# A change to a kernel

A Trainium2 kernel in Tile. Each change is traced through the code before it is run; then its result is given, and at the end why.

## The inputs

From the reference program:

~~~python
D_MODEL = 1024
BATCH = 1
SEQ = 512
DEPTH = 2
N_A = DEPTH // 2
N_B = DEPTH - N_A
CONV_W = 3
HEAD_DIM = 64
N_HEADS = D_MODEL // HEAD_DIM
N_KV_HEADS = 4
GROUP = N_HEADS // N_KV_HEADS
WINDOW = 128
BLOCK = 128
ROT_DIM = HEAD_DIM // 4
ROPE_THETA = 500000.0
D_FF = ((8 * D_MODEL // 3 + 255) // 256) * 256
EPS = 1e-6
NEG = -1e30
kernel_name = "yoco_shortconv_swa_sink_hybrid"
_drawn_inputs = setup_inputs
def setup_inputs(seed: int = 0) -> dict:
    key = jax.random.key(seed)
    ks = jax.random.split(key, 24)
    f32 = jnp.float32
    D, F = D_MODEL, D_FF
    QD = N_HEADS * HEAD_DIM
    KVD = N_KV_HEADS * HEAD_DIM
    def nrm(k, shape, fan_in):
        return jax.random.normal(k, shape, f32) * (fan_in ** -0.5)
    def gain(k, shape):
        return 1.0 + 0.05 * jax.random.normal(k, shape, f32)
    return {
        "x": jax.random.normal(ks[0], (BATCH, SEQ, D), f32),
        "a_pre_norm": gain(ks[1], (N_A, D)),
        "a_w_in": nrm(ks[2], (N_A, D, 3 * D), D),
        "a_conv_w": nrm(ks[3], (N_A, CONV_W, D), CONV_W),
        "a_w_out": nrm(ks[4], (N_A, D, D), D),
        "a_post_norm": gain(ks[5], (N_A, D)),
        "ffn_pre_norm": gain(ks[6], (DEPTH, D)),
        "ffn_w_gate_up": nrm(ks[7], (DEPTH, D, 2 * F), D),
        "ffn_w_down": nrm(ks[8], (DEPTH, F, D), F),
        "ffn_post_norm": gain(ks[9], (DEPTH, D)),
        "kv_norm": gain(ks[10], (D,)),
        "w_kv": nrm(ks[11], (D, 2 * KVD), D),
        "b_pre_norm": gain(ks[12], (N_B, D)),
        "b_w_q": nrm(ks[13], (N_B, D, QD), D),
        "b_sinks": 0.5 * jax.random.normal(ks[14], (N_B, N_HEADS), f32),
        "b_w_o": nrm(ks[15], (N_B, QD, D), QD),
        "b_post_norm": gain(ks[16], (N_B, D)),
    }
def setup_inputs(seed=0):
    import zlib
    import numpy as np
    out = dict(_drawn_inputs(seed))
    spreads = {}
    factors = {'b_sinks': 5.944}
    for name, (base, spread) in spreads.items():
        noise = np.random.default_rng([zlib.crc32(name.encode()), seed]).standard_normal(out[name].shape)
        drawn = base * np.exp(spread * noise) if base else spread * noise
        out[name] = __import__('jax').numpy.asarray(drawn.astype(out[name].dtype))
    for name, factor in factors.items():
        out[name] = (out[name] * factor).astype(out[name].dtype)
    return out
~~~

## The kernel

This version passes the check below.

~~~python
from contextlib import ExitStack
import numpy as np
import concourse.bass as bass
import concourse.tile as tile
from concourse import mybir
from concourse._compat import with_exitstack
from concourse.masks import make_identity
F32 = mybir.dt.float32
F32R = mybir.dt.float32r
AF = mybir.ActivationFunctionType
ALU = mybir.AluOpType
PSUM = bass.MemoryType.PSUM
P = 128
D = 1024
S = 512
KT = D // P
F = 2816
NF = F // P
ROUNDS = [(0, 6), (6, 14), (14, 22)]
TAIL = 4
LEAD = 2
ORDER = (
    "S0 N1- M0 T0 O- P0 Q0 g0 L0 T1 R- P1 E00 L1 E01 K Q1 Z0 W0 T2 P2 L2 S1 z0 M1 T3 W1 P3 H- L3 W2 G N0 Q2 g1 E10 E11 Q3 Z1 W3 z1"
)
STEP = {
    "S": "scores", "M": "maxima", "E": "exponents", "N": "normalise", "T": "turn", "P": "high",
    "L": "low", "W": "weigh", "O": "out", "Q": "project", "R": "rotate", "H": "split",
    "G": "weights", "g": "weights", "Z": "project", "z": "out",
}
HALVES = [(0, 256), (256, 512)]
HALVES_LAST = HALVES
HD = 64
NH = 16
NKV = 4
NB = 4
EPS = 1e-6
G_APRE, G_APOST, G_KV, G_BPRE, G_BPOST = 0, 8, 16, 24, 32
G_FPRE = (40, 48)
G_FPOST = (56, 64)
G_CONV = 72
N_GAIN = 96
@with_exitstack
def yoco_kernel(
    ctx: ExitStack,
    tc: tile.TileContext,
    xT: bass.AP,
    gains: bass.AP,
    sinks: bass.AP,
    tables: bass.AP,
    w_in: bass.AP,
    w_out: bass.AP,
    w_gu: bass.AP,
    w_dn: bass.AP,
    w_k: bass.AP,
    w_v: bass.AP,
    w_q: bass.AP,
    w_o: bass.AP,
    outT: bass.AP,
):
    nc = tc.nc
    E = mybir.EngineType
    const = ctx.enter_context(tc.tile_pool(name="const", bufs=1))
    big = ctx.enter_context(tc.tile_pool(name="big", bufs=45))
    rows_mix = ctx.enter_context(tc.tile_pool(name="rows_mix", bufs=8))
    wraw = ctx.enter_context(tc.tile_pool(name="wraw", bufs=3))
    wsp = ctx.enter_context(tc.tile_pool(name="wsp", bufs=7))
    sqs = ctx.enter_context(tc.tile_pool(name="sqs", bufs=2))
    small = ctx.enter_context(tc.tile_pool(name="small", bufs=3))
    ps_mm = ctx.enter_context(tc.tile_pool(name="ps_mm", bufs=3, space=PSUM))
    ps_sc = ctx.enter_context(tc.tile_pool(name="ps_sc", bufs=2, space=PSUM))
    ps_pt = ctx.enter_context(tc.tile_pool(name="ps_pt", bufs=2, space=PSUM))
    ps_sm = ctx.enter_context(tc.tile_pool(name="ps_sm", bufs=1, space=PSUM))
    VW = (2 * NKV + 1) * HD
    uid = [0]
    def name(s):
        uid[0] += 1
        return f"{s}_{uid[0]}"
    def slot(s, dt=F32, w=S):
        return big.tile([P, w], dt, tag="slot", name=name(s), padded_shape=[P, S])
    turn = [0]
    def bank(s, pool=None):
        if pool is None:
            pool = (ps_mm, ps_sc, ps_pt, ps_mm, ps_sc, ps_pt, ps_mm)[turn[0] % 7]
            turn[0] += 1
        return pool.tile([P, S], F32, tag="bank", name=name(s))
    def mix_rows(s, dt=F32, w=S):
        return rows_mix.tile([P, w], dt, tag="mix", name=name(s), padded_shape=[P, VW])
    ident = const.tile([P, P], F32, name="ident")
    make_identity(nc, ident)
    ones = const.tile([P, P], F32, name="ones")
    nc.vector.memset(ones, 1.0)
    mhalf = const.tile([P, 4], F32, name="mhalf")
    nc.vector.memset(mhalf, -0.5)
    gt = const.tile([P, N_GAIN], F32, name="gt")
    tb = const.tile([P, 2 * S + 2 * P], F32, name="tb")
    snk = const.tile([P, NH], F32, name="snk")
    nsnk = const.tile([P, NH], F32, name="nsnk")
    def g(col, k):
        return gt[:, col + k : col + k + 1]
    def split_weights(src, n=KT * P, raw=None, cuts=None):
        if raw is None:
            raw = wraw.tile([P, KT * P], F32, tag="raw", name=name("raw"))
            nc.sync.dma_start(raw[:, :n], src)
        hi = wsp.tile([P, KT * P], F32R, tag="whi", name=name("whi"))
        lo = wsp.tile([P, KT * P], F32R, tag="wlo", name=name("wlo"))
        cuts = cuts or [0, n]
        for c0, c1 in zip(cuts, cuts[1:]):
            nc.scalar.activation(hi[:, c0:c1], raw[:, c0:c1], AF.Copy)
            nc.vector.tensor_tensor(
                out=lo[:, c0:c1], in0=raw[:, c0:c1], in1=hi[:, c0:c1].bitcast(F32),
                op=ALU.subtract,
            )
        return hi, lo
    def mm3(out, whi, wlo, xhi, xlo, start, stop, **kw):
        nc.tensor.matmul(out, whi, xlo, start=start, stop=False, **kw)
        nc.tensor.matmul(out, whi, xhi, start=False, stop=False, **kw)
        nc.tensor.matmul(out, wlo, xhi, start=False, stop=stop, **kw)
    def split_gain(h, col, k, hi, lo, c0=0, c1=S):
        nc.scalar.activation(hi[:, c0:c1], h[:, c0:c1], AF.Copy, scale=g(col, k))
        nc.vector.scalar_tensor_tensor(
            out=lo[:, c0:c1], in0=h[:, c0:c1], scalar=g(col, k),
            in1=hi[:, c0:c1].bitcast(F32), op0=ALU.mult, op1=ALU.subtract,
        )
    def add_square(acc, src, k, c0, c1, eng):
        if k == KT - 1 and len(acc) > 1:
            nc.scalar.activation(acc[1][:, c0:c1], src, AF.Square)
            return
        acc = acc[0]
        if k == 0:
            nc.scalar.activation(acc[:, c0:c1], src, AF.Square)
            return
        sq = sqs.tile([P, c1 - c0], F32, tag="sq", name=name("sq"), padded_shape=[P, S])
        nc.scalar.activation(sq, src, AF.Square)
        eng.tensor_tensor(out=acc[:, c0:c1], in0=acc[:, c0:c1], in1=sq, op=ALU.add)
    def token_rstd(accs, c0, c1, rc, pre=None):
        b0, b1 = c0 // P, c1 // P
        pc = ps_sm.tile([P, S], F32, tag="sm", name=name("pc"))
        for b in range(b0, b1):
            for i, a in enumerate(accs):
                nc.tensor.matmul(
                    pc[:, b : b + 1], a[:, b * P : (b + 1) * P], ones[:, 0:1],
                    start=i == 0, stop=i == len(accs) - 1,
                )
        v = small.tile([P, 4], F32, tag="v", name=name("v"))
        if pre is None:
            nc.vector.tensor_scalar(
                out=v[:, b0:b1], in0=pc[:, b0:b1], scalar1=1.0 / D, scalar2=EPS,
                op0=ALU.mult, op1=ALU.add,
            )
        else:
            for b in range(b0, b1):
                nc.vector.tensor_scalar(
                    out=v[:, b : b + 1], in0=pc[:, b : b + 1], scalar1=pre[1][:, b : b + 1],
                    scalar2=EPS, op0=ALU.mult, op1=ALU.add,
                )
        nc.gpsimd.tensor_tensor(
            out=rc[:, b0:b1], in0=v[:, b0:b1], in1=mhalf[:, b0:b1], op=ALU.pow
        )
    def token_rows(rc, c0, c1, pre=None):
        pb = ps_sm.tile([P, S], F32, tag="sm", name=name("pb"))
        for b in range(c0 // P, c1 // P):
            dg = small.tile([P, P], F32, tag="dg", name=name("dg"))
            nc.vector.tensor_scalar(
                out=dg, in0=ident, scalar1=rc[:, b : b + 1],
                scalar2=None if pre is None else pre[0][:, b : b + 1],
                op0=ALU.mult, op1=ALU.bypass if pre is None else ALU.mult,
            )
            nc.tensor.matmul(pb[:, b * P : (b + 1) * P], ones, dg, start=True, stop=True)
        return pb
    hs = [const.tile([P, S], F32, name=f"h{k}") for k in range(KT)]
    first = [wraw.tile([P, KT * P], F32, tag="raw", name=name("raw")) for _ in range(3)]
    nc.sync.dma_start(gt, gains)
    nc.sync.dma_start(hs[0], xT[0])
    nc.sync.dma_start(first[0][:, : 2 * P], w_in[0, 0, :, : 2 * P])
    nc.sync.dma_start(first[1][:, : 2 * P], w_in[0, 1, :, : 2 * P])
    nc.sync.dma_start(hs[1], xT[1])
    nc.sync.dma_start(first[0][:, 2 * P :], w_in[0, 0, :, 2 * P :])
    nc.sync.dma_start(hs[2], xT[2])
    nc.sync.dma_start(first[1][:, 2 * P :], w_in[0, 1, :, 2 * P :])
    for k in range(3, KT):
        nc.sync.dma_start(hs[k], xT[k])
    nc.sync.dma_start(first[2], w_in[0, 2])
    nc.scalar.dma_start(tb, tables)
    nc.scalar.dma_start(snk, sinks.partition_broadcast(P))
    nc.vector.tensor_scalar(out=nsnk, in0=snk, scalar1=-1.0, scalar2=None, op0=ALU.mult)
    ctab, stab = tb[:, 0:S], tb[:, S : 2 * S]
    mask = tb[:, 2 * S : 2 * S + 2 * P]
    class Residual:
        def __init__(self, mix, gpost, gpres, pre=None, halves=HALVES):
            self.mix, self.gpost, self.gpres, self.pre = mix, gpost, gpres, pre
            self.halves = halves
            self.acc = [slot("acc"), slot("acc")]
            self.mix_rc = small.tile([P, 4], F32, tag="mrc", name=name("mrc"))
            self.x = [[None] * KT for _ in gpres]
            if gpres:
                self.acch = slot("acch")
                self.cols = small.tile([P, 4], F32, tag="cols", name=name("cols"))
                self.rows = slot("rrow")
        def split(self, n, k, c0, c1):
            if self.x[n][k] is None:
                self.x[n][k] = (slot("xhi", F32R), slot("xlo", F32R))
            split_gain(hs[k], self.gpres[n], k, *self.x[n][k], c0, c1)
        def sums(self, hf):
            token_rstd(self.acc, *self.halves[hf], self.mix_rc, self.pre)
        def factors(self, hf):
            self.pb = token_rows(self.mix_rc, *self.halves[hf], self.pre)
        def update(self, hf, k0, k1):
            c0, c1 = self.halves[hf]
            for k in range(k0, k1):
                m = self.mix[k]
                nc.vector.tensor_tensor(
                    out=m[:, c0:c1], in0=m[:, c0:c1], in1=self.pb[:, c0:c1], op=ALU.mult
                )
                nc.vector.scalar_tensor_tensor(
                    out=hs[k][:, c0:c1], in0=m[:, c0:c1], scalar=g(self.gpost, k),
                    in1=hs[k][:, c0:c1], op0=ALU.mult, op1=ALU.add,
                )
                if self.gpres:
                    self.split(0, k, c0, c1)
                    add_square([self.acch], hs[k][:, c0:c1], k, c0, c1, nc.gpsimd)
                else:
                    (nc.sync, nc.scalar)[k % 2].dma_start(outT[k, :, c0:c1], hs[k][:, c0:c1])
        def others(self):
            for n in range(1, len(self.gpres)):
                for k in range(KT):
                    self.split(n, k, 0, S)
        def next_sums(self, hf):
            token_rstd([self.acch], *HALVES[hf], self.cols)
        def next_rows(self, hf):
            c0, c1 = HALVES[hf]
            pb = token_rows(self.cols, c0, c1)
            nc.scalar.activation(self.rows[:, c0:c1], pb[:, c0:c1], AF.Copy)
        def step(self, hf, k):
            if (hf, k) == (0, 1):
                self.sums(1)
                self.update(0, 6, 8)
            if (hf, k) == (0, 4):
                self.factors(1)
                self.update(1, 0, 8)
            if (hf, k) == (1, 3):
                self.next_sums(0)
            if (hf, k) == (1, 6):
                self.next_rows(0)
    def project(ps, w, x, halves):
        whi, wlo = w
        for c0, c1 in halves:
            for k in range(KT):
                kk = slice(k * P, (k + 1) * P)
                mm3(ps[:, c0:c1], whi[:, kk], wlo[:, kk], x[k][0][:, c0:c1], x[k][1][:, c0:c1],
                    k == 0, k == KT - 1)
    def project_first(pss, ws, x, then):
        for hf, (c0, c1) in enumerate(HALVES):
            for k in range(KT):
                kk = slice(k * P, (k + 1) * P)
                for ps, (whi, wlo) in zip(pss, ws):
                    mm3(ps[:, c0:c1], whi[:, kk], wlo[:, kk],
                        x[k][0][:, c0:c1], x[k][1][:, c0:c1], k == 0, k == KT - 1)
                then(hf, k)
    FULL = [(0, S)]
    xs = [(slot("xhi", F32R), slot("xlo", F32R)) for _ in range(KT)]
    accx = slot("accx")
    split_gain(hs[0], G_APRE, 0, *xs[0])
    cuts = [0, 2 * P, KT * P]
    ws = [split_weights(None, raw=first[t], cuts=cuts if t < 2 else None) for t in range(3)]
    for k in range(KT):
        if k:
            split_gain(hs[k], G_APRE, k, *xs[k])
    for k in range(KT):
        add_square([accx], hs[k], k, 0, S, nc.gpsimd)
    ys = []
    rows = None
    for f in range(KT):
        if f:
            ws = [split_weights(w_in[f, t]) for t in range(3)]
        pc, pu, pb = bank("pc"), bank("pu"), bank("pb")
        if f == 0:
            for k in range(KT):
                kk = slice(k * P, (k + 1) * P)
                for ps, (whi, wlo) in zip((pc, pu), ws):
                    mm3(ps, whi[:, kk], wlo[:, kk], *xs[k], k == 0, k == KT - 1)
            project(pb, ws[2], xs, FULL)
            rows = slot("rrow")
            cols = small.tile([P, 4], F32, tag="cols", name=name("cols"))
            token_rstd([accx], 0, S, cols)
            pr = token_rows(cols, 0, S)
            nc.scalar.activation(rows, pr, AF.Copy)
        else:
            for ps, w in zip((pc, pu, pb), ws):
                project(ps, w, xs, FULL)
        cr = slot("cr")
        nc.vector.tensor_tensor(out=cr, in0=pc, in1=rows, op=ALU.mult)
        ur = slot("ur")
        nc.vector.tensor_tensor(out=ur, in0=pu, in1=rows, op=ALU.mult)
        cu = slot("cu")
        nc.gpsimd.tensor_tensor(out=cu, in0=cr, in1=ur, op=ALU.mult)
        br = slot("br")
        nc.vector.tensor_tensor(out=br, in0=pb, in1=rows, op=ALU.mult)
        t = slot("t")
        nc.vector.tensor_scalar(
            out=t, in0=cu, scalar1=g(G_CONV, 16 + f), scalar2=None, op0=ALU.mult
        )
        for lag, tap in ((1, 1), (2, 0)):
            nc.vector.scalar_tensor_tensor(
                out=t[:, lag:], in0=cu[:, : S - lag], scalar=g(G_CONV, 8 * tap + f),
                in1=t[:, lag:], op0=ALU.mult, op1=ALU.add,
            )
        y = slot("y")
        nc.gpsimd.tensor_tensor(out=y, in0=t, in1=br, op=ALU.mult)
        hi, lo = slot("yhi", F32R), slot("ylo", F32R)
        nc.scalar.activation(hi, y, AF.Copy)
        nc.vector.tensor_tensor(out=lo, in0=y, in1=hi.bitcast(F32), op=ALU.subtract)
        ys.append((hi, lo))
    def finish(part, load, res, ahead):
        ws = {m: load(m) for m in range(KT - TAIL, KT)}
        ready = []
        with tc.manual_schedule(engines={E.PE}):
            for hf, (c0, c1) in enumerate(res.halves):
                for i, m in enumerate(range(KT - TAIL, KT)):
                    with tc.high_priority():
                        part(m, ws[m], c0, c1, nc.vector)
                    if len(ready) < len(ahead) and (hf == 1 or i > 0):
                        ready.append(ahead[len(ready)]())
                    if hf == 1:
                        if i == 0:
                            res.sums(0)
                        else:
                            if i == 1:
                                res.factors(0)
                            res.update(0, 2 * i - 2, 2 * i)
        return ready
    def mixer_out(wsrc, x, res, ahead, add=False):
        n = len(x)
        mix = res.mix
        def load(m):
            if not add:
                mix[m] = mix_rows("mix")
            return split_weights(wsrc(m), n * P)
        def part(m, w, c0, c1, eng):
            ps = bank("pmix")
            for k in range(n):
                kk = slice(k * P, (k + 1) * P)
                mm3(ps[:, c0:c1], w[0][:, kk], w[1][:, kk], x[k][0][:, c0:c1], x[k][1][:, c0:c1],
                    k == 0, k == n - 1)
            mc = mix[m][:, c0:c1]
            if add:
                nc.vector.tensor_tensor(out=mc, in0=ps[:, c0:c1], in1=mc, op=ALU.add)
                add_square(res.acc, mc, m, c0, c1, eng)
            else:
                nc.vector.tensor_copy(mc, ps[:, c0:c1])
                add_square(res.acc, ps[:, c0:c1], m, c0, c1, eng)
        for m in range(KT - TAIL):
            part(m, load(m), 0, S, nc.gpsimd)
        return finish(part, load, res, ahead)
    def first_weights(l):
        return [lambda f=f, j=j: split_weights(w_gu[l, f, j]) for f in range(2) for j in range(2)]
    res = Residual([None] * KT, G_APOST, [G_FPRE[0]])
    ws = mixer_out(lambda m: w_out[m], ys, res, first_weights(0))
    def ffn(l, before, ws, gpres, ahead):
        xs, rows = before.x[0], before.rows
        mix = [None] * KT
        c2 = small.tile([P, 4], F32, tag="c2", name=name("c2"))
        res = Residual(mix, G_FPOST[l], gpres, (before.cols, c2),
                       HALVES if gpres else HALVES_LAST)
        def gate(pg, pu):
            gr = slot("gr")
            nc.vector.tensor_tensor(out=gr, in0=pg, in1=rows, op=ALU.mult)
            sg = slot("sg")
            nc.scalar.activation(sg, gr, AF.Sigmoid)
            nc.gpsimd.tensor_tensor(out=gr, in0=gr, in1=sg, op=ALU.mult)
            a = slot("a")
            nc.vector.tensor_tensor(out=a, in0=pu, in1=gr, op=ALU.mult)
            hi, lo = slot("ahi", F32R), slot("alo", F32R)
            nc.scalar.activation(hi, a, AF.Copy)
            nc.vector.tensor_tensor(out=lo, in0=a, in1=hi.bitcast(F32), op=ALU.subtract)
            acts.append((hi, lo))
        def weights(f):
            return [split_weights(w_gu[l, f, j]) for j in range(2)]
        for rd, (f0, f1) in enumerate(ROUNDS):
            acts = []
            if rd == 0:
                pss = [bank("pgu") for _ in ws]
                with tc.manual_schedule(engines={E.PE}):
                    project_first(pss, ws, xs, before.step)
                    ws = weights(2)
                    more = [bank("pgu") for _ in ws]
                    for i, (ps, w) in enumerate(zip(more, ws)):
                        project(ps, w, xs, [(0, 256)])
                        if i == 0:
                            before.next_sums(1)
                        project(ps, w, xs, [(256, 512)])
                        if i == 0:
                            before.next_rows(1)
                pss += more
                nc.vector.scalar_tensor_tensor(
                    out=c2, in0=before.cols, scalar=1.0 / D, in1=before.cols,
                    op0=ALU.mult, op1=ALU.mult,
                )
                for i in range(0, len(pss), 2):
                    gate(*pss[i : i + 2])
                f0 = 3
            for f in range(f0, f1):
                pss = []
                for w in weights(f):
                    pss.append(bank("pgu"))
                    project(pss[-1], w, xs, FULL)
                gate(*pss)
            f0 = ROUNDS[rd][0]
            final = rd == len(ROUNDS) - 1
            n = f1 - f0
            def load(m):
                return split_weights(w_dn[l, m, :, f0 * P : f1 * P], n * P)
            def part(m, w, c0, c1, eng):
                ps = bank("pdn")
                for k in range(n):
                    kk = slice(k * P, (k + 1) * P)
                    mm3(ps[:, c0:c1], w[0][:, kk], w[1][:, kk],
                        acts[k][0][:, c0:c1], acts[k][1][:, c0:c1], k == 0, k == n - 1)
                if rd == 0:
                    mix[m] = mix_rows("mix")
                    nc.scalar.activation(mix[m], ps, AF.Copy)
                    return
                mc = mix[m][:, c0:c1]
                nc.vector.tensor_tensor(out=mc, in0=ps[:, c0:c1], in1=mc, op=ALU.add)
                if final:
                    add_square(res.acc, mc, m, c0, c1, eng)
            for m in range(KT - (TAIL if final else 0)):
                part(m, load(m), 0, S, nc.gpsimd)
        return res, finish(part, load, res, ahead)
    def kv_weights(src):
        return lambda: split_weights(src)
    res, ws = ffn(0, res, ws, [G_KV, G_BPRE], [
        kv_weights(w_k[0]), kv_weights(w_k[1]),
        kv_weights(w_v[:, 0 : KT * P]), kv_weights(w_v[:, KT * P :])])
    xkv, xq = res.x
    wk, wv = ws[:2], ws[2:]
    pk = [bank("pk", ps_pt) for _ in range(2)]
    pv2 = [bank("pv", ps_sc) for _ in range(2)]
    pv = [pv2[j // 2][:, (j % 2) * 256 : (j % 2 + 1) * 256] for j in range(NB)]
    def values(j, k):
        w = wv[k // 4]
        kk = slice((k % 4) * 256, (k % 4 + 1) * 256)
        tk = slice(j * P, (j + 1) * P)
        mm3(pv[j], xkv[k][0][:, tk], xkv[k][1][:, tk], w[0][:, kk], w[1][:, kk],
            k == 0, k == KT - 1)
    swap = [(i + 8) % 16 if i < 16 else i for i in range(32)]
    def rope(ps, eng):
        sh = slot("sh")
        nc.vector.stream_shuffle(sh, ps, swap)
        a = slot("ra")
        nc.vector.tensor_tensor(out=a, in0=ps, in1=rcos, op=ALU.mult)
        eng.tensor_tensor(out=sh, in0=sh, in1=rsin, op=ALU.mult)
        eng.tensor_tensor(out=a, in0=a, in1=sh, op=ALU.add)
        return a
    def rope_split(a, eng):
        hi, lo = slot("rhi", F32R), slot("rlo", F32R)
        nc.scalar.activation(hi, a, AF.Copy)
        eng.tensor_tensor(out=lo, in0=a, in1=hi.bitcast(F32), op=ALU.subtract)
        return hi, lo
    class Queries:
        def __init__(self, t):
            self.t = t
            self.ps = None
        def weights(self):
            self.w = split_weights(w_q[self.t])
        def project(self, part):
            if part == 0:
                self.ps = bank("pq", ps_mm)
            whi, wlo = self.w
            for k in (2 * part, 2 * part + 1):
                kk = slice(k * P, (k + 1) * P)
                mm3(self.ps, whi[:, kk], wlo[:, kk], *xq[k], k == 0, k == KT - 1)
        def rotate(self, eng=nc.gpsimd):
            self.rot = rope(self.ps, eng)
        def split(self, eng=nc.gpsimd):
            self.hi, self.lo = rope_split(self.rot, eng)
    class Heads:
        def __init__(self, t):
            self.t = t
            self.pss, self.pe, self.sums, self.turned = {}, {}, {}, {}
        def spans(self, half):
            return [(i, slice(i * 256 + (P if half == i == 0 else 0), (i + 1) * 256))
                    for i in range(2)]
        def scores(self, half):
            khi, klo = ks[self.t // 4]
            qhi, qlo = qs[self.t].hi, qs[self.t].lo
            self.pss[half] = pss = [bank("psc", ps_sc) for _ in range(2)]
            for i, cc in self.spans(half):
                n = 2 * half + i
                q = slice(n * P, (n + 1) * P)
                kk = slice(max(n - 1, 0) * P, (n + 1) * P)
                for e in range(2):
                    r = slice(e * HD, (e + 1) * HD)
                    mm3(pss[e][:, cc], qhi[r, q], qlo[r, q], khi[r, kk], klo[r, kk], True, True)
        def maxima(self, half):
            pss = self.pss[half]
            mx = small.tile([P, 2, 2], F32, tag="mx", name=name("mx"))
            self.pe[half] = pe = [slot("s") for _ in range(2)]
            for i, cc in self.spans(half):
                for e in range(2):
                    nc.vector.tensor_tensor_reduce(
                        out=pe[e][:, cc], in0=pss[e][:, cc],
                        in1=mask[:, 256 - (cc.stop - cc.start) :],
                        scale=1.0, scalar=-3e38, op0=ALU.add, op1=ALU.max,
                        accum_out=mx[:, e, i : i + 1],
                    )
            nsk = nsnk[:, 2 * self.t : 2 * self.t + 2].unsqueeze(2).to_broadcast([P, 2, 2])
            nm = small.tile([P, 2, 2], F32, tag="nm", name=name("nm"))
            nc.vector.scalar_tensor_tensor(
                out=nm, in0=mx, scalar=-0.125, in1=nsk, op0=ALU.mult, op1=ALU.min
            )
            se = small.tile([P, 2, 2], F32, tag="se", name=name("se"))
            nc.vector.tensor_tensor(out=se, in0=nm, in1=nsk, op=ALU.subtract)
            self.nm, self.se = nm, se
        def exponents(self, half, i):
            pe, nm, se = self.pe[half], self.nm, self.se
            if i == 0:
                rs = small.tile([P, 2, 2], F32, tag="rs", name=name("rs"))
                nc.scalar.activation(se, se, AF.Exp)
                self.sums[half] = se, rs
            se, rs = self.sums[half]
            cc = self.spans(half)[i][1]
            for e in range(2):
                nc.scalar.activation(
                    pe[e][:, cc], pe[e][:, cc], AF.Exp, bias=nm[:, e, i : i + 1],
                    scale=0.125, accum_out=rs[:, e, i : i + 1],
                )
        def normalise(self, half):
            se, rs = self.sums[half]
            pe = self.pe[half]
            nc.vector.tensor_tensor(out=se, in0=se, in1=rs, op=ALU.add)
            rd = small.tile([P, 2, 2], F32, tag="rd", name=name("rd"))
            nc.vector.reciprocal(out=rd, in_=se)
            for i, cc in self.spans(half):
                for e in range(2):
                    nc.vector.tensor_scalar(
                        out=pe[e][:, cc], in0=pe[e][:, cc], scalar1=rd[:, e, i : i + 1],
                        scalar2=None, op0=ALU.mult,
                    )
        def turn(self, j):
            pt = bank("pt", ps_pt)
            nq = 2 if j < NB - 1 else 1
            for e in range(2):
                for typ in range(nq):
                    n = j + typ
                    c = (n % 2) * 256 + (P if typ == 0 else 0)
                    nc.tensor.transpose(
                        pt[:, (e * nq + typ) * P : (e * nq + typ + 1) * P],
                        self.pe[n // 2][e][:, c : c + P], ident,
                    )
            self.turned[j] = (pt, slot("phi", F32R), slot("plo", F32R), nq)
        def high(self, j):
            pt, phi, plo, nq = self.turned[j]
            nc.scalar.activation(phi[:, : 2 * nq * P], pt[:, : 2 * nq * P], AF.Copy)
        def low(self, j):
            pt, phi, plo, nq = self.turned[j]
            wd = 2 * nq * P
            nc.vector.tensor_tensor(
                out=plo[:, :wd], in0=pt[:, :wd], in1=phi[:, :wd].bitcast(F32), op=ALU.subtract
            )
        def weigh(self, j):
            if j == 0:
                self.po = bank("po", ps_mm)
            hk = 2 * (self.t // 4)
            _, phi, plo, nq = self.turned[j]
            for e in range(2):
                vc = slice((2 * hk + 1 + e) * HD, (2 * hk + 3 + e) * HD)
                pc = slice(e * nq * P, (e + 1) * nq * P)
                mm3(self.po[:, j * P : (j + nq) * P], vt[j][0][:, vc], vt[j][1][:, vc],
                    phi[:, pc], plo[:, pc], j == 0 and e == 0, j == NB - 1 and e == 1,
                    skip_group_check=True)
        def out(self):
            hi, lo = slot("ohi", F32R), slot("olo", F32R)
            nc.scalar.activation(hi, self.po, AF.Copy)
            nc.vector.tensor_tensor(out=lo, in0=self.po, in1=hi.bitcast(F32), op=ALU.subtract)
            at.append((hi, lo))
    EARLY = 4
    mix_o = [None] * KT
    class Early:
        def __init__(self, m):
            self.m = m
        def weights(self):
            self.w = split_weights(w_o[self.m, :, : EARLY * P], EARLY * P)
        def project(self):
            self.ps = bank("pe", ps_mm)
            for k in range(EARLY):
                kk = slice(k * P, (k + 1) * P)
                mm3(self.ps, self.w[0][:, kk], self.w[1][:, kk], *at[k], k == 0, k == EARLY - 1)
        def out(self):
            mix_o[self.m] = slot("mixo")
            nc.scalar.activation(mix_o[self.m], self.ps, AF.Copy)
    cols, rows = res.cols, res.rows
    qs = [Queries(t) for t in range(KT)]
    hp = [Heads(t) for t in range(KT)]
    early = [Early(m) for m in range(KT)]
    at = []
    with tc.manual_schedule(engines={E.PE}):
        for t in range(LEAD):
            qs[t].weights()
        for hf, (c0, c1) in enumerate(HALVES):
            for k in range(KT):
                kk = slice(k * P, (k + 1) * P)
                for ps, (whi, wlo) in zip(pk, wk):
                    mm3(ps[:, c0:c1], whi[:, kk], wlo[:, kk],
                        xkv[k][0][:, c0:c1], xkv[k][1][:, c0:c1], k == 0, k == KT - 1)
                values(2 * hf, k)
                res.step(hf, k)
            if hf == 1:
                res.next_sums(1)
            for k in range(KT):
                values(2 * hf + 1, k)
            if hf == 0:
                res.others()
        res.next_rows(1)
        rcos, rsin = slot("rcos"), slot("rsin")
        nc.vector.tensor_tensor(out=rcos, in0=rows, in1=ctab, op=ALU.mult)
        nc.vector.tensor_tensor(out=rsin, in0=rows, in1=stab, op=ALU.mult)
        ks = [rope_split(rope(pk[0], nc.vector), nc.vector)]
        vt = []
        def value_tiles(j):
            pair = []
            for part in ("vhi", "vlo"):
                v = mix_rows(part, F32R, VW)
                nc.gpsimd.memset(v.bitcast(F32), 0.0)
                pair.append(v)
            rc = cols[:, j : j + 1]
            src = pv[j].rearrange("p (h d) -> p h d", d=HD)
            dst = [v[:, HD:].rearrange("p (h d) -> p h d", d=2 * HD)[:, :, :HD] for v in pair]
            nc.scalar.activation(dst[0], src, AF.Copy, scale=rc)
            nc.vector.scalar_tensor_tensor(
                out=dst[1], in0=src, scalar=rc, in1=dst[0].bitcast(F32),
                op0=ALU.mult, op1=ALU.subtract,
            )
            vt.append(pair)
        for j in range(NB):
            value_tiles(j)
        for t in range(LEAD):
            for part in range(4):
                qs[t].project(part)
            if t < LEAD - 1:
                qs[t].rotate(nc.vector)
                qs[t].split(nc.vector)
        qs[LEAD].weights()
    with tc.manual_schedule(engines={E.PE, E.DVE, E.Activation, E.Pool}):
        for i in range(KT + 2):
            for c in ORDER.split():
                if c == "K":
                    if i == 0:
                        ks.append(rope_split(rope(pk[1], nc.vector), nc.vector))
                    continue
                late = c.endswith("-")
                op, n = c[0], [int(d) for d in c[1:].rstrip("-")]
                t = i - late
                if op in "SMENTPLWO":
                    t -= op in "TPLWO"
                    of = hp
                elif op in "QRH":
                    t += LEAD
                    of = qs
                elif op == "G":
                    t += LEAD + 1
                    of = qs
                else:
                    t = 2 * (t - EARLY - 1) + n.pop(0)
                    of = early
                if 0 <= t < len(of) and not (op in "RH" and t < LEAD - 1):
                    getattr(of[t], STEP[op])(*n)
    res = Residual(mix_o, G_BPOST, [G_FPRE[1]])
    ws = mixer_out(lambda m: w_o[m, :, EARLY * P :], at[EARLY:], res, first_weights(1), add=True)
    res, _ = ffn(1, res, ws, [], [])
    res.sums(1)
    res.update(0, 6, 8)
    res.factors(1)
    res.update(1, 0, 8)
def _lay_out(x, a_pre_norm, a_w_in, a_conv_w, a_w_out, a_post_norm, ffn_pre_norm,
             ffn_w_gate_up, ffn_w_down, ffn_post_norm, kv_norm, w_kv, b_pre_norm, b_w_q,
             b_sinks, b_w_o, b_post_norm):
    c = np.ascontiguousarray
    def cols(v):
        return np.asarray(v).reshape(KT, P).T
    def stationary(w, n):
        w = np.asarray(w)
        k = w.shape[0] // P
        return w.reshape(k, P, n, P).transpose(2, 1, 0, 3).reshape(n, P, k * P)
    heads = np.arange(NH).reshape(NKV // 2, 2, NH // NKV).transpose(0, 2, 1).ravel()
    wq = np.asarray(b_w_q[0]).reshape(D, NH, HD)[:, heads].reshape(D, NH * HD)
    wo = np.asarray(b_w_o[0]).reshape(NH, HD, D)[heads].reshape(NH * HD, D)
    gains = np.concatenate(
        [cols(a_pre_norm[0]), cols(a_post_norm[0]), cols(kv_norm), cols(b_pre_norm[0]),
         cols(b_post_norm[0]), cols(ffn_pre_norm[0]), cols(ffn_pre_norm[1]),
         cols(ffn_post_norm[0]), cols(ffn_post_norm[1])]
        + [cols(a_conv_w[0][i]) for i in range(3)], axis=1)
    half = 8
    inv = np.float32(500000.0) ** (-np.arange(0, 16, 2, dtype=np.float32) / np.float32(16))
    ang = np.arange(S, dtype=np.float32)[None, :] * inv[:, None].astype(np.float32)
    tables = np.zeros((P, 2 * S + 2 * P), np.float32)
    tables[:, :S] = 1.0
    for b in (0, HD):
        tables[b : b + half, :S] = np.cos(ang)
        tables[b + half : b + 2 * half, :S] = np.cos(ang)
        tables[b : b + half, S : 2 * S] = -np.sin(ang)
        tables[b + half : b + 2 * half, S : 2 * S] = np.sin(ang)
    qi, kj = np.arange(P)[:, None], np.arange(2 * P)[None, :]
    diff = P + qi - kj
    tables[:, 2 * S :] = np.where((diff >= 0) & (diff < P), 0.0, -1e30)
    wi = stationary(a_w_in[0], 3 * KT).reshape(3, KT, P, D)
    gu = np.stack([stationary(ffn_w_gate_up[l], 2 * NF).reshape(2, NF, P, D) for l in range(2)])
    kv = np.asarray(w_kv)
    return {
        "xT": c(np.asarray(x)[0].T.reshape(KT, P, S)),
        "gains": c(gains),
        "sinks": c(np.asarray(b_sinks)[0][heads]),
        "tables": tables,
        "w_in": c(wi[[1, 2, 0]].transpose(1, 0, 2, 3)),
        "w_out": c(stationary(a_w_out[0], KT)),
        "w_gu": c(gu.transpose(0, 2, 1, 3, 4)),
        "w_dn": c(np.stack([stationary(ffn_w_down[l], KT) for l in range(2)])),
        "w_k": c(stationary(kv[:, :256], 2)),
        "w_v": c(kv[:, 256:].reshape(KT, P, 256).transpose(1, 0, 2).reshape(P, KT * 256)),
        "w_q": c(stationary(wq, KT)),
        "w_o": c(stationary(wo, KT)),
    }
def kernel(**inputs):
    import concourse.bacc as _bacc
    from concourse.bass_utils import run_bass_kernel_spmd as _run
    nc = _bacc.Bacc("TRN2", target_bir_lowering=False, num_devices=1)
    arrays, args = {}, []
    for n, a in _lay_out(**inputs).items():
        arrays[f"in_{n}_dram"] = a
        args.append(nc.dram_tensor(f"in_{n}_dram", a.shape, mybir.dt.from_np(a.dtype),
                                   kind="ExternalInput").ap())
    args.append(nc.dram_tensor("out_0_dram", (KT, P, S), F32, kind="ExternalOutput").ap())
    with tile.TileContext(nc) as tc:
        yoco_kernel(tc, *args)
    r = _run(nc, [arrays], core_ids=[0])
    return np.ascontiguousarray(r.results[0]["out_0_dram"].reshape(D, S).T)[None]
~~~

## The check

Each version is built for the chip and then run in the instruction-level simulator with its race detector on. The run must end, and the outputs must be finite and agree with the reference within bounds. A version can fail by a data race, a semaphore race, a deadlock, NaN or inf, wrong values, a read of memory that it has not written, or a refusal by the build. The simulator fills memory that was never written with NaN and refuses most reads of bytes that still belong to an earlier tile. Tile gives a tile its slot at its first write; tiles of one tag take their slots in the order in which the code first writes them, while other ready work may be reordered; a deadlock over slots is found when the kernel is built.

## Change 1, to the kernel above

~~~diff
--- before.py
+++ after.py
@@ -59,6 +59,7 @@
 ):
     nc = tc.nc
     E = mybir.EngineType
+    ALL = {E.PE, E.DVE, E.Activation, E.Pool}
     const = ctx.enter_context(tc.tile_pool(name="const", bufs=1))
     big = ctx.enter_context(tc.tile_pool(name="big", bufs=45))
     rows_mix = ctx.enter_context(tc.tile_pool(name="rows_mix", bufs=8))
@@ -233,9 +234,10 @@
         def step(self, hf, k):
             if (hf, k) == (0, 1):
                 self.sums(1)
-                self.update(0, 6, 8)
+                self.update(0, 4, 7)
             if (hf, k) == (0, 4):
                 self.factors(1)
+                self.update(0, 7, 8)
                 self.update(1, 0, 8)
             if (hf, k) == (1, 3):
                 self.next_sums(0)
@@ -310,23 +312,30 @@
         nc.scalar.activation(hi, y, AF.Copy)
         nc.vector.tensor_tensor(out=lo, in0=y, in1=hi.bitcast(F32), op=ALU.subtract)
         ys.append((hi, lo))
-    def finish(part, load, res, ahead):
-        ws = {m: load(m) for m in range(KT - TAIL, KT)}
+    def finish(part, take, load, res, ahead):
+        tail = range(KT - TAIL, KT)
+        ws = {m: load(m) for m in tail}
         ready = []
-        with tc.manual_schedule(engines={E.PE}):
-            for hf, (c0, c1) in enumerate(res.halves):
-                for i, m in enumerate(range(KT - TAIL, KT)):
-                    with tc.high_priority():
-                        part(m, ws[m], c0, c1, nc.vector)
-                    if len(ready) < len(ahead) and (hf == 1 or i > 0):
+        with tc.manual_schedule(engines=ALL):
+            c0, c1 = res.halves[0]
+            for i, m in enumerate(tail):
+                take(m, part(m, ws[m], c0, c1), c0, c1, nc.vector)
+                if i > 0 and len(ready) < len(ahead):
+                    ready.append(ahead[len(ready)]())
+            c0, c1 = res.halves[1]
+            for i, m in enumerate(tail):
+                ps = part(m, ws[m], c0, c1)
+                if i == 1:
+                    res.factors(0)
+                take(m, ps, c0, c1, nc.vector)
+                if i == 0:
+                    res.sums(0)
+                    if len(ready) < len(ahead):
                         ready.append(ahead[len(ready)]())
-                    if hf == 1:
-                        if i == 0:
-                            res.sums(0)
-                        else:
-                            if i == 1:
-                                res.factors(0)
-                            res.update(0, 2 * i - 2, 2 * i)
+                if i == 1:
+                    res.update(0, 0, 2)
+                if i == 2:
+                    res.update(0, 2, 4)
         return ready
     def mixer_out(wsrc, x, res, ahead, add=False):
         n = len(x)
@@ -335,12 +344,14 @@
             if not add:
                 mix[m] = mix_rows("mix")
             return split_weights(wsrc(m), n * P)
-        def part(m, w, c0, c1, eng):
+        def part(m, w, c0, c1):
             ps = bank("pmix")
             for k in range(n):
                 kk = slice(k * P, (k + 1) * P)
                 mm3(ps[:, c0:c1], w[0][:, kk], w[1][:, kk], x[k][0][:, c0:c1], x[k][1][:, c0:c1],
                     k == 0, k == n - 1)
+            return ps
+        def take(m, ps, c0, c1, eng):
             mc = mix[m][:, c0:c1]
             if add:
                 nc.vector.tensor_tensor(out=mc, in0=ps[:, c0:c1], in1=mc, op=ALU.add)
@@ -349,8 +360,8 @@
                 nc.vector.tensor_copy(mc, ps[:, c0:c1])
                 add_square(res.acc, ps[:, c0:c1], m, c0, c1, eng)
         for m in range(KT - TAIL):
-            part(m, load(m), 0, S, nc.gpsimd)
-        return finish(part, load, res, ahead)
+            take(m, part(m, load(m), 0, S), 0, S, nc.gpsimd)
+        return finish(part, take, load, res, ahead)
     def first_weights(l):
         return [lambda f=f, j=j: split_weights(w_gu[l, f, j]) for f in range(2) for j in range(2)]
     res = Residual([None] * KT, G_APOST, [G_FPRE[0]])
@@ -379,7 +390,7 @@
             acts = []
             if rd == 0:
                 pss = [bank("pgu") for _ in ws]
-                with tc.manual_schedule(engines={E.PE}):
+                with tc.manual_schedule(engines=ALL):
                     project_first(pss, ws, xs, before.step)
                     ws = weights(2)
                     more = [bank("pgu") for _ in ws]
@@ -409,12 +420,14 @@
             n = f1 - f0
             def load(m):
                 return split_weights(w_dn[l, m, :, f0 * P : f1 * P], n * P)
-            def part(m, w, c0, c1, eng):
+            def part(m, w, c0, c1):
                 ps = bank("pdn")
                 for k in range(n):
                     kk = slice(k * P, (k + 1) * P)
                     mm3(ps[:, c0:c1], w[0][:, kk], w[1][:, kk],
                         acts[k][0][:, c0:c1], acts[k][1][:, c0:c1], k == 0, k == n - 1)
+                return ps
+            def take(m, ps, c0, c1, eng):
                 if rd == 0:
                     mix[m] = mix_rows("mix")
                     nc.scalar.activation(mix[m], ps, AF.Copy)
@@ -424,8 +437,8 @@
                 if final:
                     add_square(res.acc, mc, m, c0, c1, eng)
             for m in range(KT - (TAIL if final else 0)):
-                part(m, load(m), 0, S, nc.gpsimd)
-        return res, finish(part, load, res, ahead)
+                take(m, part(m, load(m), 0, S), 0, S, nc.gpsimd)
+        return res, finish(part, take, load, res, ahead)
     def kv_weights(src):
         return lambda: split_weights(src)
     res, ws = ffn(0, res, ws, [G_KV, G_BPRE], [
@@ -640,7 +653,7 @@
                 qs[t].rotate(nc.vector)
                 qs[t].split(nc.vector)
         qs[LEAD].weights()
-    with tc.manual_schedule(engines={E.PE, E.DVE, E.Activation, E.Pool}):
+    with tc.manual_schedule(engines=ALL):
         for i in range(KT + 2):
             for c in ORDER.split():
                 if c == "K":
@@ -668,7 +681,7 @@
     ws = mixer_out(lambda m: w_o[m, :, EARLY * P :], at[EARLY:], res, first_weights(1), add=True)
     res, _ = ffn(1, res, ws, [], [])
     res.sums(1)
-    res.update(0, 6, 8)
+    res.update(0, 4, 8)
     res.factors(1)
     res.update(1, 0, 8)
 def _lay_out(x, a_pre_norm, a_w_in, a_conv_w, a_w_out, a_post_norm, ffn_pre_norm,
~~~

### Trace

1. Hunks in order.
 - `ALL` names the engines PE, DVE, Activation and Pool. It is only a set.
 - `Residual.step`: at (0,1), `update(0, 6, 8)` becomes `update(0, 4, 7)`. At (0,4), `update(0, 7, 8)` is added after `factors(1)`. Touches tag "sm" in `ps_sm`, `self.pb`, `mix`, `hs`, `acch`.
 - `finish`: takes `take`, fixes order on four engines instead of one, drops `high_priority`, and runs `update(0, 0, 2)` and `update(0, 2, 4)`; the old `update(0, 4, 6)` is gone. Touches "sm", "bank", "whi"/"wlo", "raw".
 - `mixer_out` and the two `ffn` hunks: `part` returns its bank and `take` evacuates it.
 - `ffn` round 0: `manual_schedule(engines=ALL)`.
 - Attention loop: the same set under a new name.
 - End: `update(0, 4, 8)` between `sums(1)` and `factors(1)`.

2. Are all chunks of half 0 covered once? `finish` does 0-1 and 2-3. `step` (0,1) does 4, 5, 6, and (0,4) does 7. For the last residual, `finish` does 0-3 and the tail does 4-7. Each chunk is updated once, and `acch` starts at k=0 by an Activation write before the Pool adds. Coverage holds.

3. Does `take` see the right operands? In `mixer_out`, `part` writes `ps[:, c0:c1]` and `take` reads exactly that range. In `ffn` round 0, `take` reads the whole `ps`, and it is called only with 0..S there. `mix[m]` is made by `load` or in round 0 before any later use. `final` and `acts` in the closures passed to `finish` hold their last-round values, as `finish` is called after the loop. The operands are the same, legal ones.

4. Can `finish` block over weights? `wsp` has 7 slots per tag. The four tail loads take 4. In half 0, i = 1, 2, 3 add three, making 7. The eighth load, if `ahead` has four, comes after `part` of half 1, i=0, which is the last reader of the first tail weight. Its release is therefore earlier in written order on PE, and the hi/lo writers wait for work already placed. That closes it.

5. Can `finish` block over "sm"? `ps_sm` has `bufs=1`. At i=0 `sums(0)` writes `pc`, and the DVE `tensor_scalar` reads it. At i=1 `factors(0)` writes `pb`. Every reader of `pc` stands before the first write of `pb`, so the slot passes on. `update(0, 0, 2)` and `update(0, 2, 4)` read this `pb`, called pb0 here. The readers for chunks 4-6 are still to come when `finish` returns, so pb0 keeps the only slot across the boundary.

6. Round 0 of the first `ffn`: `project_first(pss, ws, xs, before.step)` now under `ALL`. At (0,1) the text is:
 `self.sums(1)` then `self.update(0, 4, 7)`.
 `sums(1)` calls `token_rstd`, which makes a new `pc` with tag "sm" and writes it on PE by `nc.tensor.matmul(pc[:, b : b + 1], ...)`, b = 2, 3. It then reads it on DVE: `nc.vector.tensor_scalar(out=v[:, b0:b1], in0=pc[:, b0:b1], ...)`. After that, `update` reads pb0 on DVE: `in1=self.pb[:, c0:c1]`, for k = 4, 5, 6.
 Question: can `pc` get its slot? There is one slot, held by pb0 until its accessors are done, and these include the three DVE multiplies.

7. Following the question by engine, in written order:
 - PE: the first `pc` matmul waits for pb0 to be released.
 - DVE: the `tensor_scalar` reading `pc` waits for that matmul.
 - DVE next: the multiplies for k = 4, 5, 6, the readers of pb0, stand behind that `tensor_scalar`.
 With DVE held to written order, the multiplies cannot pass it. The cycle is pb0 release → multiply k=4 → `tensor_scalar` on `pc` → `pc` matmul → pb0 release. It does not depend on timing.

8. Why did the earlier text survive the same `sums(1)` before `update(0, 6, 8)`? Its block named only `{E.PE}`, so DVE work was free: the ready multiplies on pb0 could go ahead of the `tensor_scalar`, pb0 was released, and PE continued. The change to `ALL` removes exactly that freedom. The body of `manual_schedule` is not printed; its use around the hand-ordered `ORDER` loop, and the PE blocks, show it keeps the written order on the engines it names.

9. (0,4) has a second fault. `factors(1)` rebinds `self.pb` to a new tile, pb1. `token_rows` writes only b = 2, 3, that is columns 256:512. Then `update(0, 7, 8)` reads `self.pb[:, 0:256]`, meaning pb1's columns 0:256, which nobody wrote under that tile. The half-0 factors were in pb0. The simulator would refuse that as earlier tile's bytes or unwritten data. This holds also in the K/V block, where `res.step` is called with only PE fixed. No line rebinds `self.pb` between.

10. Remaining places. The tail `sums(1)`, `update(0, 4, 8)`, `factors(1)` lies outside any fixed block, so DVE may run the pb0 readers before the `pc` read, and `self.pb` is still pb0 there. The attention hunk names the same four engines as before and alters nothing.

11. Weighing: the cycle of steps 6-7 is certain on every schedule and concerns slots, so it is found while the kernel is built. The bad read of step 9 would be met only once a build had finished. The forecast is a deadlock over the single "sm" slot, with an unwritten read standing behind it.

Verdict before the run: it deadlocks (chance of passing: 3 in 100).

### Result

The version deadlocked.

~~~text
DeadlockException: Deadlock detected!
Tile raw_352_2063 (needed by I-2064, InstDMACopy from kernel.py::104) is waiting for a slot of tag 'raw' of pool 'wraw' (bufs=3); all of that tag's slots are held by raw_321_1898, raw_324_1904, raw_349_2057.
Tile pc_292_1611 (needed by I-1612, InstMatmult from kernel.py::141) is waiting for a slot of tag 'sm' of pool 'ps_sm' (bufs=1); all of that tag's slots are held by pb_263_1472.
If the tiles on a line above must be live at the same time, raise bufs= for their tag or give some of them another tag.
  line 745, in kernel: with tile.TileContext(nc) as tc:
~~~

## Trying a fix

Steps 6 and 7 found it: `pc_292_1611` is the `sums(1)` tile, `pb_263_1472` is pb0; `raw_352_2063` is prefetch stuck behind. Every pb0 reader must precede `sums(1)`; chunk 7 too, which also cures step 9. The tail lies outside fixed order, so it stays.

~~~diff
--- before.py
+++ after.py
@@ -234,9 +234,8 @@
         def step(self, hf, k):
             if (hf, k) == (0, 1):
+                self.update(0, 4, 8)
                 self.sums(1)
-                self.update(0, 4, 7)
             if (hf, k) == (0, 4):
                 self.factors(1)
-                self.update(0, 7, 8)
                 self.update(1, 0, 8)
             if (hf, k) == (1, 3):
~~~

The four multiplies on the old factor tile now precede the new `pc`, so the single "sm" slot is released by work written earlier, and chunk 7 reads columns written for it. Six banks of seven and six weight slots of seven are live in round 0; about 35 of 45 big slots in `finish`. What remains is a fault the deadlock hid in the newly fixed four-engine order, which the counts make unlikely. Chance of passing: 88 in 100.

The patched version passed the check.

The run confirms that the patched order builds and passes, though not on a chip. The patch cures the fault and gives up holding chunk 7 back until (0,4). The tail still writes `sums(1)` before `update(0, 4, 8)`; it would need the same swap, or another way to release pb0 first, if DVE were fixed there. The forecast's "about 35 of 45 big slots" is too high: `finish` splits only chunks 0 to 3, so 16 + 8 + 3 = 27.

## Why change 1 failed

One slot and a fixed order decide the case: on an ordered engine, every reader of the old tile has to be written before the first reader of the next tile in that slot. This comes from the code and the message. In the passing kernel the `ffn` round 0 block fixed only `{E.PE}`, so the DVE reads written after `sums(1)` could go ahead of the read of the new `pc`.

On a chip. The build stops while the instructions are being ordered, so no program exists and nothing reaches a chip.

The trace in hindsight. Steps 5 to 8 decided it. The result bears out what step 8 inferred about `manual_schedule`, whose body is not printed. Step 3 is false on one point that changes nothing: in the `mixer_out` call with `add=True`, `mix[m]` is made by `Early.out`, not by `load` or in round 0. Step 9's second fault never ran in the failing version, which did not build; the patched version removes it, since chunk 7 is now updated before `factors(1)` rebinds `self.pb`. The trace did not foresee the 'raw' line of the message; step 4 counted the `wsp` slots only.

To carry over. When a change fixes written order on more engines, check each tag whose slots can all be held, one slot being the tightest case: on an ordered engine, every use of the tile whose slot is needed must be written before the first instruction of that engine that waits, directly or through another engine, for the next tile.
